# A change to a kernel

A Trainium2 kernel in raw Bass for eight cores. Each change is traced through the code before it is run; then its result is given, and at the end why.

## The inputs

From the reference program:

~~~python
D_MODEL = 1024
BATCH = 1
SEQ = 512
DEPTH = 2
CHUNK = 64
EPS = 1e-6
N_A_LAYERS = DEPTH // 2
N_B_LAYERS = DEPTH - N_A_LAYERS
SSM_EXPAND = 2
D_INNER = SSM_EXPAND * D_MODEL
SSM_HEAD_DIM = 64
N_SSM_HEADS = D_INNER // SSM_HEAD_DIM
N_SSM_GROUPS = 8
HEADS_PER_GROUP = N_SSM_HEADS // N_SSM_GROUPS
D_STATE = 128
SSM_CONV = 4
D_CONV_CH = D_INNER + 2 * N_SSM_GROUPS * D_STATE
D_IN_PROJ = D_INNER + D_CONV_CH + N_SSM_HEADS
ATT_HEAD_DIM = 64
N_Q_HEADS = D_MODEL // ATT_HEAD_DIM
N_KV_HEADS = 4
Q_PER_KV = N_Q_HEADS // N_KV_HEADS
Q_DIM = N_Q_HEADS * ATT_HEAD_DIM
KV_DIM = N_KV_HEADS * ATT_HEAD_DIM
WINDOW = 128
WINDOW_CHUNKS = WINDOW // CHUNK
D_FF = 2816
FFN_CONV = 3
kernel_name = "yoco_mamba2_swa_sink_convffn"
~~~

The reference program's inputs, by name, type and shape, before any split over the cores:

~~~text
x: float32 [1, 512, 1024]
a_norm_pre: float32 [1, 1024]
a_in_proj: float32 [1, 1024, 6176]
a_conv_w: float32 [1, 4, 4096]
a_conv_b: float32 [1, 4096]
a_dt_bias: float32 [1, 32]
a_a_log: float32 [1, 32]
a_d_skip: float32 [1, 32]
a_gate_norm: float32 [1, 2048]
a_out_proj: float32 [1, 2048, 1024]
a_norm_post: float32 [1, 1024]
kv_norm: float32 [1024]
w_kv: float32 [1024, 512]
b_kv: float32 [512]
b_norm_pre: float32 [1, 1024]
w_q: float32 [1, 1024, 1024]
b_q: float32 [1, 1024]
sinks: float32 [1, 16]
w_o: float32 [1, 1024, 1024]
b_o: float32 [1, 1024]
b_norm_post: float32 [1, 1024]
f_norm_pre: float32 [2, 1024]
f_up: float32 [2, 1024, 5632]
f_conv_w: float32 [2, 3, 5632]
f_conv_b: float32 [2, 5632]
f_down: float32 [2, 2816, 1024]
f_norm_post: float32 [2, 1024]
~~~

## The kernel

This version passes the check below. Parts that the changes do not touch are left out, as marked.

~~~python
from contextlib import ExitStack
import numpy as np
import concourse.bass as bass
from concourse import mybir
from concourse.alu_op_type import AluOpType as ALU
F32, F32R = mybir.dt.float32, mybir.dt.float32r
ACT = mybir.ActivationFunctionType
AX_X = mybir.AxisListType.X
EXP_SET = "natural_log_exp_and_others"
P = 128
CORES = 8
DM, SEQ, EPS = 1024, 512, 1e-6
KT = DM // P
DI, NG, NH = 2048, 8, 32
HG = NH // NG
SC = 128
DFF = 2816
# ... lines 18 to 25 stand in the diff
NU = NV + 2
HALO = 4
NC_ = NU + HALO
W0, WC0, V0, Q0T = SEQ - NU, SEQ - NC_, SEQ - NV, SEQ - NQ
L2 = 3 * SC - W0
CS0 = 2 * SC - 1
NCS, CW = SEQ - CS0, W0 - CS0
OUT_K = DI // P
GROUP_SLABS = 6
N_IN = NG * GROUP_SLABS
# ... lines 36 to 46 left out
FIRST_BANKS = (2, 0, 1, 7, 4, 5)
# ... lines 48 to 53 left out
PLACES, _order = [], list(range(RING))
for _n in range(N_SLABS):
# ... lines 56 to 59 left out
    PLACES.append((_place, _held[-1] if _held else None, len(_held) + 1))
    _order.append(_place)
_cols, _n = {}, 0
for _name, _count in (("a_pre", KT), ("a_conv", 4 * 32), ("a_convb", 32), ("a_gate", OUT_K), ("a_post", KT),
                      ("kvn", KT), ("b_kv", 4), ("b_pre", KT), ("b_q", KT), ("b_o", KT), ("b_post", KT),
                      ("f_pre", 2 * KT), ("f_conv", 2 * 3 * 2 * FT), ("f_convb", 2 * 2 * FT), ("f_post", 2 * KT)):
# ... lines 66 to 73 stand in the diff
    def done(self, ins):
        ins.then_inc(self.sem, 1)
        self.n += 1
    def wait(self):
        self.eng.wait_ge(self.sem, self.n)
    def link(self, ins):
        self.done(ins)
        self.wait()
def mid(ap, n):
    p, f = ap.shape
    return ap.rearrange("p (o f) -> p o f", o=1).to_broadcast([p, n, f])
def col(k, name, i):
    return k.par[:, COL[name] + i:COL[name] + i + 1]
# ... lines 87 to 94 stand in the diff
            sp.wait_ge(k.slab_used, N_IN)
        sp.dma_start(k.raw[place], k.d_slabs[n * P:(n + 1) * P, :]).then_inc(k.raw_loaded[place], 16)
    def x_tiles(*tiles):
        for c in tiles:
            sp.dma_start(k.h[:, c, :], k.d_x[:, c, :]).then_inc(k.x_loaded[c], 16)
    sp.dma_start(k.wdt[:, :], k.d_wdt).then_inc(k.wdt_loaded, 16)
    sp.dma_start(k.par[:, :], k.d_par).then_inc(k.par_loaded, 16)
# ... lines 102 to 107 left out
    sp.dma_start(k.hpar[:, :], k.d_hpar).then_inc(k.small_loaded, 16)
    sp.dma_start(k.dtmask[:, :], k.d_dtmask).then_inc(k.small_loaded, 16)
    for half in range(2):
        rows = slice(64 * half, 64 * half + 64)
        sp.dma_start(k.dskip[rows, :], k.d_dskip[half:half + 1, :].to_broadcast([64, 16])).then_inc(k.small_loaded, 16)
    for n in range(3, U0):
        slab(n)
    sp.dma_start(k.nsink[:, :], k.d_sinks.to_broadcast([NQ, 16])).then_inc(k.late_loaded, 16)
    sp.dma_start(k.amask[:, :], k.d_amask).then_inc(k.late_loaded, 16)
    sp.dma_start(k.colmask[:, :], k.d_colmask.to_broadcast([P, NQ])).then_inc(k.late_loaded, 16)
    sp.dma_start(k.rows[:, :], k.d_rows.to_broadcast([OUT, DM])).then_inc(k.late_loaded, 16)
    for n in range(U0, N_SLABS):
        slab(n)
    for half in range(2):
        sp.wait_ge(k.final_done, half + 1)
        t = slice(half * 512, (half + 1) * 512)
        sp.dma_start(k.d_out[:, t], k.down[:, half, :]).then_inc(k.stored, 16)
    sp.wait_ge(k.stored, 32)
def pool_program(k, pool):
    pool.memset(k.ones[:, :], 1.0).then_inc(k.ones_set, 1)
# ... lines 128 to 130 left out
    pool.affine_select(out=k.tri[:, :], in_=k.ones[:, :], compare_op=ALU.is_ge, fill=0.0,
                       base=0, pattern=[[1, P]], channel_multiplier=-1).then_inc(k.consts_ready, 1)
    def add_squares(t, width):
        for c in range(1, KT):
            pool.wait_ge(k.bsq_done, 16 * t + KT + c + 1)
            if c > 1:
# ... lines 137 to 167 stand in the diff
    def weights(n, c, w=P):
        return k.raw[PLACES[n][0]][:, c * w:(c + 1) * w]
    def slab(n, bank, block):
        slab_ready(n)
        for c in range(KT):
            last = block(n, c, bank)
        last.then_inc(k.slab_used, 1)
    def first_slabs(jobs, parts_done, base, also=None, skew=0):
        for step in range(KT + skew * (len(jobs) - 1)):
# ... lines 177 to 180 left out
            for j, (n, bank, block) in enumerate(jobs):
# ... lines 182 to 187 left out
                if c == KT - 1:
                    last.then_inc(k.slab_used, 1)
    pe.wait_ge(k.ones_set, 1)
    pe.wait_ge(k.consts_ready, 2)
    def keep_clock(n, bank=7, at=0):
        for _ in range(n):
            last = pe.matmul(ps[:, bank, at:at + P], k.ones[:, :], k.ones[:, :], start=True, stop=True)
        return last
    def ssd_1(g):
        p = g % 2
        pe.wait_ge(k.xbc_done, g * 4 + 2)
        if g == 0:
            pe.wait_ge(k.z_scaled, 2)
            pe.wait_ge(k.xbc_scaled, 4)
# ... lines 202 to 217 left out
        pe.matmul(ps[:, 3, L2:NU], k.bt[p][:, 3 * SC:], k.ct[p][:, L2:NU], start=True, stop=True).then_inc(k.cb_ready, 1)
    def ssd_2(g):
        pe.wait_ge(k.btok_done, g + 1)
        pe.wait_ge(k.xtok_done, g * 4 + 4)
        pe.wait_ge(k.cbm_done, g + 1)
        for c in range(3):
            out = ps[:, 4, c * 256:(c + 1) * 256] if c < 2 else ps[:, 3, 0:256]
# ... lines 225 to 231 stand in the diff
                last = pe.matmul(ps[r, 5 + j, t], k.xdt[:, c, hh * 64:hh * 64 + 64],
                                 k.csb[g % 2][:, hh, CW + t.start:CW + t.stop], start=True, stop=True)
        last.then_inc(k.ydiag_ready, 1)
    def ssd_4(g):
        pe.wait_ge(k.state_done, g + 1)
        for j, bank in enumerate((7, 4)):
            for c, t in enumerate((slice(0, L2), slice(L2, NU))):
                last = pe.matmul(ps[:, bank, t], k.hst[:, c, j * P:(j + 1) * P], k.ct[g % 2][:, t], start=True, stop=True)
        last.then_inc(k.yoff_ready, 1)
    def ssd_5(g):
        pe.wait_ge(k.gsq_added, g + 1)
        pe.matmul(ps[:, 3, 0:NU], k.ones[:, :], k.gsq[0][:, :], start=True, stop=True).then_inc(k.gate_sums_ready, 1)
# ... lines 244 to 250 stand in the diff
        g = G - 1
        for j in range(GROUP_SLABS if G < NG else 2):
            n = G * GROUP_SLABS - 2 + j
            if n < GROUP_SLABS:
                slab(n, FIRST_BANKS[n], window)
                continue
            if G == 1 and j < 5:
                pe.wait_ge(k.xbc_scaled, j - 1)
            elif j < 3:
                pe.wait_ge(k.xbc_scaled, G * 4 + j - 2)
            elif j < 5:
                pe.wait_ge(k.z_scaled, G * 2 + j - 4)
            else:
                pe.wait_ge(k.xbc_scaled, G * 4 + 1)
# ... lines 265 to 293 left out
    for G in range(1, NG + 1):
# ... lines 295 to 299 left out
    def slab_rows(n, src, width, start=False, order=range(KT), free={}):
# ... lines 301 to 466 left out
    for ct in range(CT1):
        if ct >= 3:
            pe.wait_ge(k.u1_done, ct - 2)
        for i in range(4):
# ... lines 471 to 476 left out
            last.then_inc(k.slab_used, 1)
            if n == U1 + 1:
                sum_squares(k.h1sq_done, 3)
    def down_pair(p, ct):
        for e in range(2):
            last = pe.matmul(ps[OUT * e:OUT * e + OUT, 4 + ct, :], k.f1[:, 2 * p + e, :], weights(D1 + 2 * p + e, ct, 512),
                             start=(p == 0), stop=(p == FT // 2 - 1))
            if ct:
                last.then_inc(k.slab_used, 1)
# ... lines 486 to 503 left out
        if ct == 0:
            last.then_inc(k.down_ready, 1)
# ... lines 506 to 520 stand in the diff
        return act.activation(out, out, ACT.Exp, scale=-0.5)
    act.preload_act_table_set(EXP_SET)
# ... lines 523 to 529 stand in the diff
        act.activation(k.hs[:, c, 0, :], k.h[:, c, :], ACT.Copy, scale=col(k, "a_pre", c)).then_inc(k.hi_part_done, 1)
        if c >= 2:
# ... lines 532 to 545 stand in the diff
        act.activation(k.dte[:, :], k.dta[:, :], ACT.Exp, scale=-1.0).then_inc(k.dt_exp, 1)
        act.activation(k.aneg[:, :], k.hpar[:, 1:2], ACT.Exp).then_inc(k.dt_exp, 1)
        tap0(0, 1)
        act.wait_ge(k.dt_u, 1)
# ... lines 550 to 556 stand in the diff
            act.activation(k.dtw[:, t], k.cs[:, t], ACT.Exp, scale=-1.0, bias=k.cs[:, (c + 1) * SC - 1:(c + 1) * SC]).then_inc(k.dt_exp, 1)
    def load_cs(g):
        if g >= 2:
            act.wait_ge(k.ydiag_ready, g - 1)
        rows = k.d_cs[g * HG:(g + 1) * HG, CS0:SEQ].rearrange("(o h) t -> o h t", o=1)
        act.dma_start(k.csb[g % 2][:, :, :], rows.to_broadcast([P, HG, NCS])).then_inc(k.cs_loaded[g % 2], 16)
    def tap0(G, i):
        tile = (G * 2, G * 2 + 1, G + 16, G + 24)[i]
        if G or i >= 2:
            act.wait_ge(k.xbc_done, G * 4 + i - 1)
        act.wait_ge(k.xbc_scaled, G * 4 + i + 1)
        src, dst = (k.xbc[1][:, HALO:NC_], k.cacc[1][:, 0:NU]) if i == 3 else (k.xbc[i % 2][:, :], k.cacc[i % 2][:, :])
        act.activation(dst, src, ACT.Identity, bias=col(k, "a_convb", tile), scale=col(k, "a_conv", 3 * 32 + tile)).then_inc(k.tap0_done, 1)
    def conv_silu(G, i):
# ... lines 571 to 575 left out
        act.activation(dst, k.cacc[1][:, 0:NU] if i == 3 else k.cacc[i % 2][:, :], ACT.Silu).then_inc(k.xbc_done, 1)
    def exps(g):
        act.wait_ge(k.cs_loaded[g % 2], 16 * (g // 2 + 1))
        if g >= 2:
            act.wait_ge(k.y_done, g * 2 - 2)
        for half in range(2):
            r = slice(64 * half, 64 * half + 64)
            src = k.csb[g % 2][r, :, :].rearrange("p (j e) t -> p e j t", e=2)[:, half, :, CW:NCS]
# ... lines 584 to 592 stand in the diff
            act.wait_ge(k.state_ready, g)
        act.activation(k.btok[:, :, :], ps[:, 7, 0:3 * SC].rearrange("p (c n) -> p c n", c=3), ACT.Copy).then_inc(k.btok_done, 1)
    def gate_copy(g):
# ... lines 596 to 598 left out
        act.activation(k.grstd[:, :], ps[:, 3, 0:NU], ACT.Copy).then_inc(k.gate_copied, 1)
    def gate_rstd(g):
        act.wait_ge(k.gate_copied, g + 1)
        rsqrt(k.grstd[:, :], k.grstd[:, :], scale=1.0 / (DI // NG)).then_inc(k.gate_rstd_done, 1)
    def y_squares(g):
        for j in range(2):
            act.wait_ge(k.y_done, g * 2 + j + 1)
            if j == 0 and g:
# ... lines 607 to 619 stand in the diff
            act.wait_ge(k.z_scaled, g * 2 + j + 1)
            act.activation(k.sz[:, j, :], k.sz[:, j, :], ACT.Silu).then_inc(k.z_done, 1)
        act.preload_act_table_set(EXP_SET)
# ... lines 623 to 626 left out
        if G < NG:
            load_cs(g + 1)
        if g == 0:
            b_tokens(0)
            tap0(1, 0)
            exps(0)
# ... lines 633 to 664 stand in the diff
    gate_copy(NG - 1)
    gate_rstd(NG - 1)
    def mix_squares(t, end, width):
        for m in range(KT):
            if m < KT - 1:
                act.wait_ge(k.mix_ready, (KT - 1) * t + m + 1)
            else:
                act.wait_ge(k.slab_used, end)
            act.activation(k.sqs[:, m, 0:width], ps[:, m, 0:width], ACT.Square).then_inc(k.bsq_done, 1)
        act.wait_ge(k.sq_summed, 2 * t + 1)
        rsqrt(k.rpost[:, 0:width], ps[:, 0, 256:256 + width]).then_inc(k.rstd_done, 1)
    def next_parts(t, name, off, dst, h0, width):
        for c in range(KT):
            act.wait_ge(k.h_done, KT * t + c + 1)
            act.activation(dst[:, c, :], k.h[:, c, h0:SEQ], ACT.Copy, scale=col(k, name, off + c)).then_inc(k.part_done, 1)
            act.activation(k.sqs[:, c, 0:width], k.h[:, c, h0:SEQ], ACT.Square).then_inc(k.bsq_done, 1)
        act.wait_ge(k.sq_summed, 2 * t + 2)
        rsqrt(k.rpre[:, 0:width], ps[:, 7, 0:width]).then_inc(k.rstd_done, 1)
    mix_squares(0, U0, NU)
    next_parts(0, "f_pre", 0, k.hs0, W0, NU)
    for p in range(FT):
# ... lines 686 to 689 left out
        for v in range(2):
            tile = p + v * FT
            act.activation(k.cv[q][:, v, :], k.u[q][:, v, 2:NU], ACT.Identity, bias=col(k, "f_convb", tile),
                           scale=col(k, "f_conv", 2 * 2 * FT + tile)).then_inc(k.ftap0_done, 1)
# ... lines 694 to 707 left out
    def exp_scores(u):
        act.wait_ge(k.nmax_done, u + 1)
        for i in range(4):
            act.activation(k.probs[u][:, i, :], k.probs[u][:, i, :], ACT.Exp, bias=k.nmax[u][:, i:i + 1],
                           scale=CH ** -0.5, accum_out=k.psum_[u][:, i:i + 1])
# ... lines 713 to 743 left out
    for ct in range(CT1):
# ... lines 745 to 748 left out
        for i in range(4):
            tile = 2 * ct + i % 2 + (i // 2) * FT
            last = act.activation(k.cv1[q][:, i, :], k.u1[q][:, i, 2:NQ], ACT.Identity,
                                  bias=col(k, "f_convb", 2 * FT + tile), scale=col(k, "f_conv", (3 + 2) * 2 * FT + tile))
# ... lines 753 to 756 left out
    def low_half(half):
        if half == 0:
            act.wait_ge(k.down_ready, 1)
        else:
            act.wait_ge(k.slab_used, N_SLABS)
        act.activation(k.lowd[:, half, :], ps[OUT:2 * OUT, 4 + half, :], ACT.Copy).then_inc(k.lowd_done, 1)
# ... lines 763 to 771 left out
def dve_program(k, dve):
    ps = k.ps
    own = Steps(dve, k.dve_own)
    dve.memset(k.eps[:, :], EPS).then_inc(k.eps_set, 1)
    dve.wait_ge(k.wdt_hi_done, 1)
    dve.tensor_tensor(k.wdt_lo[:, :], k.wdt[:, :], k.wdt_hi[:, :], ALU.subtract).then_inc(k.wdt_lo_done, 1)
    dve.wait_ge(k.par_loaded, 16)
    for c in range(KT):
        dve.wait_ge(k.hi_part_done, c + 1)
        dve.scalar_tensor_tensor(out=k.hs[:, c, 1, :], in0=k.h[:, c, :], scalar=col(k, "a_pre", c), in1=k.hs[:, c, 0, :],
                                 op0=ALU.mult, op1=ALU.subtract).then_inc(k.lo_part_done, 1)
        dve.wait_ge(k.sq_done, c + 1)
        if c == 0:
            dve.tensor_copy(k.acc[:, :], k.sq[0][:, :]).then_inc(k.sq_added, 1)
        else:
            dve.wait_ge(k.sq_added, c)
            dve.tensor_tensor(k.acc[:, :], k.acc[:, :], k.sq[c % 2][:, :], ALU.add).then_inc(k.sq_added, 1)
    dve.wait_ge(k.rstd_done, 1)
    def scale_xbc(G, i):
        dve.wait_ge(k.slab_used, G * GROUP_SLABS + i + 1)
        if G or i >= 2:
            dve.wait_ge(k.conv_done, G * 4 + i - 1)
            dve.wait_ge(k.tap0_done, G * 4 + i - 1)
        bank = (2, 0, 1, 2)[i] if G else FIRST_BANKS[i]
# ... lines 796 to 804 stand in the diff
        tile = (G * 2, G * 2 + 1, G + 16, G + 24)[i]
        acc, u = k.cacc[i % 2], k.xbc[i % 2]
        dve.wait_ge(k.xbc_scaled, G * 4 + i + 1)
        dve.wait_ge(k.tap0_done, G * 4 + i + 1)
        for s in (1, 2, 3):
            src, dst = (u[:, HALO - s:NC_ - s], acc[:, 0:NU]) if i == 3 else (u[:, 0:SEQ - s], acc[:, s:SEQ])
            ins = dve.scalar_tensor_tensor(out=dst, in0=src, scalar=col(k, "a_conv", (3 - s) * 32 + tile), in1=dst,
                                           op0=ALU.mult, op1=ALU.add)
            if s < 3:
                own.link(ins)
            else:
                ins.then_inc(k.conv_done, 1)
    def scale_z(g, j):
# ... lines 818 to 828 stand in the diff
        conv(0, 0)
        scale_xbc(0, 1)
        dve.wait_ge(k.dt_exp, 1)
        dve.tensor_scalar(k.dtu[:, :], k.dte[:, :], 1.0, None, ALU.add).then_inc(k.dt_u, 1)
        dve.wait_ge(k.dt_u, 1)
        own.link(dve.tensor_scalar(k.dta[:, :], k.dtu[:, :], -1.0, None, ALU.add))
        own.link(dve.tensor_tensor(k.dte[:, :], k.dte[:, :], k.dta[:, :], ALU.subtract))
    def decay_steps():
        dve.wait_ge(k.dt_exp, 3)
        own.link(dve.tensor_tensor(k.dte[:, :], k.dte[:, :], k.dtr[:, :], ALU.mult))
        own.link(dve.tensor_tensor(k.dte[:, :], k.dte[:, :], k.dtl[:, :], ALU.add))
        own.link(dve.scalar_tensor_tensor(out=k.dt_[:, :], in0=k.dtx[:, :], scalar=0.0, in1=k.dte[:, :], op0=ALU.max, op1=ALU.add))
        own.link(dve.tensor_tensor(k.dt_[:, :], k.dt_[:, :], k.dtmask[:, :], ALU.mult))
# ... lines 842 to 872 stand in the diff
        if g:
            dve.wait_ge(k.ydiag_ready, g)
        for j in range(2):
            dve.wait_ge(k.xtok_ready, g * 2 + j + 1)
            for dst, i, c0, n in ((k.xdt, 0, 2, 2), (k.xdd, 2, 0, 3)):
                h0 = g * HG + 2 * j
                w = tokv[:, c0:c0 + n, i, h0:h0 + 2].rearrange("p c (h o) -> p c h o", o=1)
                dve.tensor_tensor(dst[:, :, j * P:(j + 1) * P].rearrange("p c (h d) -> p c h d", h=2),
                                  ps[:, 5 + j, c0 * SC:(c0 + n) * SC].rearrange("p (c h d) -> p c h d", c=n, h=2),
# ... lines 882 to 890 stand in the diff
        if g:
            dve.wait_ge(k.yoff_ready, g)
        for c in (1, 2):
            w = k.dec[g % 2][:, :, c - 1:c].to_broadcast([P, HG, 64])
            before = ps[:, 4, 0:256] if c == 1 else k.hst[:, 0, :]
            own.link(dve.tensor_tensor(k.htmp[:, :].rearrange("p (h d) -> p h d", h=HG),
                                       before.rearrange("p (h d) -> p h d", h=HG), w, ALU.mult))
            added = ps[:, 4, 256:512] if c == 1 else ps[:, 3, 0:256]
            ins = dve.tensor_tensor(k.hst[:, c - 1, :], k.htmp[:, :], added, ALU.add)
# ... lines 900 to 903 left out
    def ssd_4(g):
        dve.wait_ge(k.ydiag_ready, g + 1)
        for j in range(2):
# ... lines 907 to 915 left out
            dve.tensor_tensor(k.yg[:, tile % 4, :], k.yt[j][:, :], k.sz[:, j, :], ALU.mult).then_inc(k.y_done, 1)
    def add_gate_squares(g):
        dve.wait_ge(k.gsq_done, g * 2 + 2)
        dve.tensor_tensor(k.gsq[0][:, :], k.gsq[0][:, :], k.gsq[1][:, :], ALU.add).then_inc(k.gsq_added, 1)
    def norm_y(g):
        dve.wait_ge(k.gate_rstd_done, g + 1)
# ... lines 922 to 932 stand in the diff
            dt_columns()
            scale_xbc(1, 0)
            token_columns()
        x_tokens(g)
        ssd_1(g)
# ... lines 938 to 946 stand in the diff
                scale_xbc(G, 0)
                conv(G, 0)
        ssd_3(g)
# ... lines 950 to 955 stand in the diff
            conv(G, 1)
            scale_xbc(G, 2)
            if g:
                add_gate_squares(g)
# ... lines 960 to 965 stand in the diff
    conv(0, 1)
    scale_xbc(0, 2)
# ... lines 968 to 970 left out
    for G in range(1, NG + 1):
# ... lines 972 to 974 left out
    def boundary(t, w_post, off, h0, width):
# ... lines 976 to 982 left out
        for c in range(KT):
            own.wait()
            dve.tensor_tensor(k.h[:, c, h0:SEQ], k.h[:, c, h0:SEQ], k.mix[:, c, 0:width], ALU.add).then_inc(k.h_done, 1)
# ... lines 986 to 989 left out
    def f_product(p):
# ... lines 991 to 993 left out
        dve.tensor_tensor(k.f0[:, p, :], k.cv[q][:, 0, :], k.cv[q][:, 1, :], ALU.mult).then_inc(k.f_prod_done, 1)
    for p in range(FT):
        q, b = p % 2, 2 * (p % 3)
        dve.wait_ge(k.slab_used, U0 + 2 * p + 2)
        dve.tensor_tensor(k.u[q][:, :, :], ps[:, b:b + 2, 0:NU], mid(k.rpre[:, 0:NU], 2), ALU.mult).then_inc(k.u_done, 1)
# ... lines 999 to 1001 left out
        for s in (1, 2):
            for v in range(2):
# ... lines 1004 to 1008 left out
                ins = dve.scalar_tensor_tensor(out=k.cv[q][:, v, :], in0=k.u[q][:, v, 2 - s:NU - s], scalar=w, in1=k.cv[q][:, v, :],
# ... lines 1010 to 1038 left out
        for i, bank in enumerate(SCORE_BANKS[u]):
# ... lines 1040 to 1045 left out
        own.link(dve.scalar_tensor_tensor(out=k.nmax[u][:, :], in0=k.rmax[u][:, :], scalar=-(CH ** -0.5), in1=sink, op0=ALU.mult, op1=ALU.min))
# ... lines 1047 to 1106 left out
    for ct in range(CT1):
# ... lines 1108 to 1115 left out
        for s in (1, 2):
            if s == 2:
                own.wait()
            for i in range(4):
                tile = 2 * ct + i % 2 + (i // 2) * FT
                ins = dve.scalar_tensor_tensor(out=k.cv1[q][:, i, :], in0=k.u1[q][:, i, 2 - s:NQ - s],
# ... lines 1122 to 1127 left out
    for half in range(2):
        dve.wait_ge(k.lowd_done, half + 1)
        dve.tensor_tensor(k.down[:, half, :], ps[0:OUT, 4 + half, :], k.lowd[:, half, :], ALU.add).then_inc(k.down_done, 1)
# ... lines 1131 to 1133 left out
    dve.tensor_tensor(k.ss[:, 2:3], k.ss[:, 0:1], k.ss[:, 1:2], ALU.add).then_inc(k.ss_added, 1)
    dve.wait_ge(k.residual_ready, 1)
    dve.wait_ge(k.rcol_done, 3)
    own.wait()
    for half in range(2):
        dve.scalar_tensor_tensor(out=k.down[:, half, :], in0=k.outw[:, half, :], scalar=k.rcol[:, 0:1], in1=ps[0:OUT, 6 + half, :],
                                 op0=ALU.mult, op1=ALU.add).then_inc(k.final_done, 1)
def trunk(nc, d_x, d_slabs, d_wdt, d_par, d_hpar, d_dskip, d_sinks, d_rows, d_dtmask, d_amask, d_colmask, d_out):
# ... lines 1142 to 1146 left out
    with ExitStack() as ctx:
        def sb(stack, name, shape, dt=F32):
            return stack.enter_context(nc.sbuf_tensor(name, shape, dt))
        def two(stack, name, shape, dt=F32):
            return [sb(stack, f"{name}{i}", shape, dt) for i in range(2)]
        k.h = sb(ctx, "h", [P, KT, SEQ])
        k.raw = [sb(ctx, f"raw{s}", [P, DM])[:, :] for s in range(RING)]
        k.par = sb(ctx, "par", [P, N_COLS])
        k.ones, k.ident, k.tri = (sb(ctx, x, [P, P]) for x in ("ones", "ident", "tri"))
        k.eps = sb(ctx, "eps", [P, 1])
        k.rpre = sb(ctx, "rpre", [P, SEQ])
        k.sq = two(ctx, "sq", [P, SEQ])
# ... lines 1159 to 1170 stand in the diff
                k.xdt, k.xdd = sb(s2, "xdt", [P, 2, 256]), sb(s2, "xdd", [P, 3, 256])
                k.cbm = sb(s2, "cbm", [P, NU])
                k.hst, k.htmp = sb(s2, "hst", [P, 2, 256]), sb(s2, "htmp", [P, 256])
                k.dec = two(s2, "dec", [P, HG, 2])
                k.tok = sb(s2, "tok", [P, 4 * 96])
                k.yt, k.yo = two(s2, "yt", [P, NU]), k.htmp[:, 0:NU]
                k.yg, k.grstd = sb(s2, "yg", [P, 4, NU]), sb(s2, "grstd", [P, NU])
                k.gsq = [k.sq[j][:, 0:NU] for j in range(2)]
                k.hpar, k.aneg = sb(s2, "hpar", [NH, 2]), sb(s2, "aneg", [NH, 1])
                k.dskip = sb(s2, "dskip", [P, OUT_K])
                with ExitStack() as s3:
# ... lines 1182 to 1190 stand in the diff
            k.nsink, k.amask, k.colmask = sb(st, "nsink", [NQ, 16]), sb(st, "amask", [NQ, NV]), sb(st, "colmask", [P, NQ])
            k.rpost = sb(st, "rpost", [P, NU])
            k.raw += [sb(st, f"more{i}", [P, DM])[:, :] for i in range(MORE)]
            k.sqs, k.mix = sb(st, "sqs", [P, KT, NU]), sb(st, "mix", [P, KT, NU])
# ... lines 1195 to 1219 left out
        k.ps = ctx.enter_context(nc.psum_tensor("ps", [P, 8, 512], F32))
        def sems(*names):
# ... lines 1222 to 1229 stand in the diff
            "wdt_hi_done", "wdt_lo_done", "dt_ready", "dt_scaled", "dt_exp", "dt_u", "cs_done")
        k.dtw_done, k.tok_ready, k.tok_done, k.cs_stored = sems(
# ... lines 1232 to 1239 stand in the diff
            "yoff_ready", "y_done")
        k.gsq_done, k.gsq_added, k.gate_copied, k.gate_sums_ready, k.gate_rstd_done, k.yn_done = sems(
            "gsq_done", "gsq_added", "gate_copied", "gate_sums_ready", "gate_rstd_done", "yn_done")
        k.mix_ready, k.bsq_done, k.bsq_added, k.sq_summed, k.h_done, k.part_done, k.warmed = sems(
            "mix_ready", "bsq_done", "bsq_added", "sq_summed", "h_done", "part_done", "warmed")
        k.u_done, k.ftap0_done, k.fconv_done, k.fsilu_done, k.f_prod_done = sems(
            "u_done", "ftap0_done", "fconv_done", "fsilu_done", "f_prod_done")
        k.hq_done, k.kv_scaled, k.kv_done, k.vtok_ready, k.vtok_done, k.qz_zeroed, k.qz_done = sems(
            "hq_done", "kv_scaled", "kv_done", "vtok_ready", "vtok_done", "qz_zeroed", "qz_done")
        k.scores_ready, k.masked, k.nmax_done, k.exp_done, k.probs_done, k.pt_ready, k.pta_done = sems(
            "scores_ready", "masked", "nmax_done", "exp_done", "probs_done", "pt_ready", "pta_done")
        k.o_ready, k.o_done, k.half_ready, k.mixt_done, k.osq_done, k.sq1_summed, k.rcol_done = sems(
            "o_ready", "o_done", "half_ready", "mixt_done", "osq_done", "sq1_summed", "rcol_done")
        k.h1_done, k.hs1_done, k.h1sq_done, k.u1_done, k.f1tap0_done, k.conv1_done, k.f1silu_done, k.f1_prod_done = sems(
            "h1_done", "hs1_done", "h1sq_done", "u1_done", "f1tap0_done", "conv1_done", "f1silu_done", "f1_prod_done")
        k.down_ready, k.lowd_done, k.down_done, k.residual_ready, k.ss_done, k.ss_added, k.final_done = sems(
            "down_ready", "lowd_done", "down_done", "residual_ready", "ss_done", "ss_added", "final_done")
        k.raw_loaded = [ctx.enter_context(nc.semaphore(f"raw_loaded{s}")) for s in range(RING + MORE)]
        k.ptb_done = [ctx.enter_context(nc.semaphore(f"ptb_done{i}")) for i in range(2)]
        k.cs_loaded = [ctx.enter_context(nc.semaphore(f"cs_loaded{i}")) for i in range(2)]
        k.x_loaded = [ctx.enter_context(nc.semaphore(f"x_loaded{c}")) for c in range(KT)]
        block = ctx.enter_context(nc.Block())
        @block.sync
        def _(sp):
            sp_program(k, sp)
        @block.gpsimd
        def _(pool):
            pool_program(k, pool)
        @block.tensor
        def _(pe):
            pe_program(k, pe)
        @block.scalar
        def _(act):
            act_program(k, act)
        @block.vector
        def _(dve):
            dve_program(k, dve)
def kernel(**inputs):
# ... lines 1278 to 1286 left out
    xbc = DI // P
# ... lines 1288 to 1317 left out
    for core in range(CORES):
        first = (core + 1) * OUT - SEQ
# ... lines 1320 to 1323 left out
        own = {
            "x": padded[core * OUT:core * OUT + SEQ].T.reshape(KT, P, SEQ).transpose(1, 0, 2),
            "dtmask": np.broadcast_to(within.astype(np.float32), (NH, SEQ)),
            "amask": np.where(seen, np.float32(0), np.float32(-1e30)),
            "colmask": within[Q0T:].astype(np.float32)[None],
        }
        own = {n: np.ascontiguousarray(v) for n, v in own.items()} | arrays
# ... lines 1331 to 1338 left out
~~~

## The check

Each version is built for the chip and then run in the instruction-level simulator with its race detector on. The run must end, and the outputs must be finite and agree with the reference within bounds. A version can fail by a data race, a semaphore race, a deadlock, NaN or inf, wrong values, a read of memory that it has not written, or a refusal by the build. The simulator fills memory that was never written with NaN and refuses most reads of bytes that still belong to an earlier tile.

## Change 1, to the kernel above

~~~diff
--- before.py
+++ after.py
@@ -18,8 +18,10 @@
 FT = DFF // P
 CH = 64
 RING = 6
-MORE = 18
+MORE = 16
+HALVES = 5
 EARLY = 4
+POOL_LOWS = 6
 OUT = CH
 NQ = OUT + 2
 NV = 3 * CH
@@ -66,8 +68,12 @@
     _cols[_name] = _n
     _n += _count
 COL, N_COLS = _cols, _n
+def split_order(n):
+    return n // GROUP_SLABS * 3 + n % GROUP_SLABS if n < N_IN and n % GROUP_SLABS < 3 else None
 class Core:
-    pass
+    def lo_ready(self, n):
+        i = split_order(n)
+        return (self.lo_pool, i + 1) if i < POOL_LOWS else (self.lo_dve, i - POOL_LOWS + 1)
 class Steps:
     def __init__(self, eng, sem):
         self.eng, self.sem, self.n = eng, sem, 0
@@ -87,8 +93,8 @@
 def sp_program(k, sp):
     def slab(n):
         place, before, _ = PLACES[n]
-        if before is not None and before < N_IN:
-            sp.wait_ge(k.lo_pool, before + 1)
+        if before is not None and split_order(before) is not None:
+            sp.wait_ge(*k.lo_ready(before))
         elif before is not None:
             sp.wait_ge(k.slab_used, before + 1)
         elif n == MORE0:
@@ -137,31 +143,41 @@
                 pool.wait_ge(k.bsq_added, t * (KT - 1) + c - 1)
             before = k.stream_sums[:, 0:width] if c > 1 else k.sqs[:, 0, 0:width]
             pool.tensor_tensor(k.stream_sums[:, 0:width], before, k.sqs[:, c, 0:width], ALU.add).then_inc(k.bsq_added, 1)
-    for n in range(N_IN):
-        s = n % RING
-        pool.wait_ge(k.hi_act, n + 1)
-        pool.tensor_tensor(k.wlo[s][:, :], k.raw[PLACES[n][0]], k.whi[s][:, :], ALU.subtract).then_inc(k.lo_pool, 1)
+    def window_part(c):
+        pool.wait_ge(k.x_loaded[c], 16)
+        pool.tensor_scalar(k.hw[:, c, :], k.h[:, c, WC0:SEQ], col(k, "a_pre", c), None, ALU.mult).then_inc(k.window_done, 1)
+    splits = [n for n in range(N_IN) if split_order(n) is not None]
+    for n in splits[:3]:
+        low_slab(k, pool, n)
+    pool.wait_ge(k.par_loaded, 16)
+    for c in range(KT):
+        window_part(c)
+    for n in splits[3:POOL_LOWS]:
+        low_slab(k, pool, n)
     add_squares(0, NU)
     add_squares(1, NV)
+def low_slab(k, eng, n):
+    i = split_order(n)
+    eng.wait_ge(k.hi_act, i + 1)
+    eng.tensor_tensor(k.wlo[i % HALVES][:, :], k.raw[PLACES[n][0]], k.whi[i % HALVES][:, :], ALU.subtract).then_inc(k.lo_ready(n)[0], 1)
 def pe_program(k, pe):
     ps = k.ps
     def parts(n, c, w=P):
-        s = n % RING
+        s = split_order(n) % HALVES
         return k.whi[s][:, c * w:(c + 1) * w], k.wlo[s][:, c * w:(c + 1) * w]
     def full(n, c, bank):
         wh, wl = parts(n, c)
         pe.matmul(ps[:, bank, :], wh, k.hs[:, c, 0, :], start=(c == 0), stop=False)
         pe.matmul(ps[:, bank, :], wh, k.hs[:, c, 1, :], start=False, stop=False)
         return pe.matmul(ps[:, bank, :], wl, k.hs[:, c, 0, :], start=False, stop=(c == KT - 1))
-    def split(n, c, bank, src, width, start, stop):
-        wh, wl = parts(n, c)
-        pe.matmul(ps[:, bank, 0:2 * width], wh, src, start=start, stop=False)
-        return pe.matmul(ps[:, bank, 0:width], wl, src[:, 0, :], start=False, stop=stop)
     def window(n, c, bank):
-        return split(n, c, bank, k.hs[:, c, :, WC0:SEQ], NC_, c == 0, c == KT - 1)
+        if n < GROUP_SLABS and n % GROUP_SLABS == 3:
+            pe.wait_ge(k.window_done, c + 1)
+        src = k.hw[:, c, :] if n % GROUP_SLABS == 3 else k.hw[:, c, HALO:]
+        return pe.matmul(ps[:, bank, 0:src.shape[1]], weights(n, c), src, start=(c == 0), stop=(c == KT - 1))
     def slab_ready(n):
-        if n < N_IN:
-            pe.wait_ge(k.lo_pool, n + 1)
+        if split_order(n) is not None:
+            pe.wait_ge(*k.lo_ready(n))
         else:
             place, _, held = PLACES[n]
             pe.wait_ge(k.raw_loaded[place], 16 * held)
@@ -225,7 +241,7 @@
             last = pe.matmul(out, k.btok[:, c, :], k.xdd[:, c, :], start=True, stop=True)
         last.then_inc(k.state_ready, 1)
     def ssd_3(g):
-        pe.wait_ge(k.m_done, g * 4 + 4)
+        pe.wait_ge(k.m_done, g * 2 + 2)
         for hh in range(HG):
             j, r = hh // 2, slice(64 * (hh % 2), 64 * (hh % 2) + 64)
             for c, t in enumerate((slice(0, L2), slice(L2, NU))):
@@ -244,7 +260,7 @@
     def token_columns():
         pe.wait_ge(k.dtw_done, 1)
         for c in range(4):
-            for i, src in enumerate((k.dt_, k.ncs, k.dtw)):
+            for i, src in enumerate((k.dt_, k.cs, k.dtw)):
                 last = pe.transpose(ps[:, 4, c * 96 + i * NH:c * 96 + (i + 1) * NH], src[:, c * SC:(c + 1) * SC], k.ident[0:NH, 0:NH])
         last.then_inc(k.tok_ready, 1)
     def in_proj_group(G):
@@ -506,15 +522,13 @@
 def act_program(k, act):
     ps = k.ps
     own = Steps(act, k.act_own)
-    made = [0]
-    def his(end):
-        for n in range(made[0], min(end, N_IN)):
-            if n >= RING:
-                act.wait_ge(k.slab_used, n - RING + 1)
-            place, _, held = PLACES[n]
-            act.wait_ge(k.raw_loaded[place], 16 * held)
-            act.activation(k.whi[n % RING][:, :], k.raw[place], ACT.Copy).then_inc(k.hi_act, 1)
-        made[0] = max(made[0], end)
+    def high(G, j):
+        n, i = G * GROUP_SLABS + j, 3 * G + j
+        if i >= HALVES:
+            act.wait_ge(k.slab_used, (i - HALVES) // 3 * GROUP_SLABS + (i - HALVES) % 3 + 1)
+        place, _, held = PLACES[n]
+        act.wait_ge(k.raw_loaded[place], 16 * held)
+        act.activation(k.whi[i % HALVES][:, :], k.raw[place], ACT.Copy).then_inc(k.hi_act, 1)
     def rsqrt(out, src, scale=1.0 / DM):
         n = src.shape[0]
         own.link(act.activation(out, src, ACT.Ln, bias=k.eps[0:n, :], scale=scale))
@@ -523,7 +537,7 @@
     act.wait_ge(k.eps_set, 1)
     act.wait_ge(k.wdt_loaded, 16)
     act.activation(k.wdt_hi[:, :], k.wdt[:, :], ACT.Copy).then_inc(k.wdt_hi_done, 1)
-    his(1)
+    high(0, 0)
     act.wait_ge(k.par_loaded, 16)
     for c in range(KT):
         act.wait_ge(k.x_loaded[c], 16)
@@ -532,14 +546,13 @@
             act.wait_ge(k.sq_added, c - 1)
         act.activation(k.sq[c % 2][:, :], k.h[:, c, :], ACT.Square).then_inc(k.sq_done, 1)
         if c in (1, 3):
-            his((c + 1) // 2 + 1)
-    his(RING)
+            high(0, (c + 1) // 2)
     act.wait_ge(k.small_loaded, 16 * 4)
     act.wait_ge(k.sums_ready, 1)
     rsqrt(k.rpre[:, :], ps[:, 6, :]).then_inc(k.rstd_done, 1)
     def softplus_steps():
         tap0(0, 0)
-        his(RING + 1)
+        high(1, 0)
         act.wait_ge(k.dt_scaled, 1)
         own.link(act.activation(k.dtx[:, :], k.dta[:, :], ACT.Identity, bias=k.hpar[:, 0:1]))
         own.link(act.activation(k.dta[:, :], k.dtx[:, :], ACT.Abs))
@@ -550,7 +563,7 @@
         own.link(act.activation(k.dtl[:, :], k.dtu[:, :], ACT.Ln))
         act.activation(k.dtr[:, :], k.dtl[:, :], ACT.Exp, scale=-1.0).then_inc(k.dt_exp, 1)
     def decay_sums():
-        act.wait_ge(k.cs_done, 1)
+        act.wait_ge(k.cs_done, 4)
         act.dma_start(k.d_cs, k.cs[:, :]).then_inc(k.cs_stored, 16)
         for c in range(4):
             t = slice(c * SC, (c + 1) * SC)
@@ -584,9 +597,18 @@
             act.activation(k.e2[g % 2][r, :, :], src, ACT.Exp).then_inc(k.e_done, 1)
         act.activation(k.dec[g % 2][:, :, :], k.csb[g % 2][:, :, 0:SC + 1:SC], ACT.Exp).then_inc(k.e_done, 1)
     def decays(g):
+        if g == 0:
+            act.wait_ge(k.tok_done, 1)
+        act.wait_ge(k.e_done, g * 3 + 3)
         for hh in range(HG):
-            act.wait_ge(k.seg_done, g * HG + hh + 1)
-            act.activation(k.csb[g % 2][:, hh, CW:NCS], k.csb[g % 2][:, hh, CW:NCS], ACT.Exp).then_inc(k.l_done, 1)
+            h = g * HG + hh
+            for c, t in ((2, slice(CW, CW + L2)), (3, slice(CW + L2, NCS))):
+                own.done(act.activation(k.csb[g % 2][:, hh, t], k.csb[g % 2][:, hh, t], ACT.Relu,
+                                        bias=k.tok[:, c * 96 + NH + h:c * 96 + NH + h + 1], scale=-1.0))
+        for j in range(2):
+            act.wait_ge(k.act_own, own.n - (0 if j else HG))
+            m = k.csb[g % 2][:, 2 * j:2 * j + 2, CW:NCS]
+            act.activation(m, m, ACT.Exp, scale=-1.0).then_inc(k.l_done, 1)
     def b_tokens(g):
         act.wait_ge(k.btok_ready, g + 1)
         if g:
@@ -607,13 +629,13 @@
                 act.wait_ge(k.gate_sums_ready, g)
             act.activation(k.gsq[j][:, :], k.yg[:, (g * 2 + j) % 4, :], ACT.Square).then_inc(k.gsq_done, 1)
     def in_group(G):
-        g, first = G - 1, G * GROUP_SLABS - 2 + RING
-        his(first + 1)
+        g = G - 1
+        if G + 1 < NG:
+            high(G + 1, 0)
         if g:
             gate_copy(g - 1)
         conv_silu(g, 2)
         conv_silu(g, 3)
-        his(first + 2)
         if g:
             b_tokens(g)
         for j in range(2):
@@ -633,32 +655,31 @@
         else:
             gate_rstd(g - 1)
         decays(g)
-        if G < NG:
-            if g == 0:
-                tap0(1, 1)
-            his(first + 3)
-            exps(g + 1)
-            if g:
-                tap0(G, 0)
         if G == NG:
             return
+        if g == 0:
+            tap0(1, 1)
+        exps(g + 1)
+        if g:
+            tap0(G, 0)
+        if G + 1 < NG:
+            high(G + 1, 1)
         conv_silu(G, 0)
-        his(first + 4)
         if g:
             tap0(G, 1)
         y_squares(g)
         conv_silu(G, 1)
         tap0(G, 2)
-        his(first + 5)
-        his(first + 6)
+        if G + 1 < NG:
+            high(G + 1, 2)
         tap0(G, 3)
     softplus_steps()
     conv_silu(0, 0)
     tap0(0, 2)
     conv_silu(0, 1)
-    his(RING + 2)
+    high(1, 1)
     tap0(0, 3)
-    his(RING + 4)
+    high(1, 2)
     for G in range(1, NG + 1):
         in_group(G)
     y_squares(NG - 1)
@@ -796,9 +817,7 @@
         if i == 3:
             if G:
                 dve.wait_ge(k.z_scaled, G * 2)
-            own.link(dve.tensor_tensor(k.wtmp[:, :, :], ps[:, bank, 0:2 * NC_].rearrange("p (a t) -> p a t", a=2),
-                                       mid(k.rpre[:, WC0:SEQ], 2), ALU.mult))
-            dve.tensor_tensor(k.xbc[1][:, 0:NC_], k.wtmp[:, 0, :], k.wtmp[:, 1, :], ALU.add).then_inc(k.xbc_scaled, 1)
+            dve.tensor_tensor(k.xbc[1][:, 0:NC_], ps[:, bank, 0:NC_], k.rpre[:, WC0:SEQ], ALU.mult).then_inc(k.xbc_scaled, 1)
         else:
             dve.tensor_tensor(k.xbc[i % 2][:, :], ps[:, bank, :], k.rpre[:, :], ALU.mult).then_inc(k.xbc_scaled, 1)
     def conv(G, i):
@@ -818,11 +837,8 @@
         dve.wait_ge(k.slab_used, g * GROUP_SLABS + GROUP_SLABS - 1 + j)
         if g:
             dve.wait_ge(k.y_done, g * 2)
-        dve.wait_ge(*((k.z_scaled, g * 2 + 1) if j else (k.xbc_scaled, g * 4 + 4)))
         bank = j if g else FIRST_BANKS[4 + j]
-        own.link(dve.tensor_tensor(k.wtmp[:, :, :], ps[:, bank, 0:2 * NC_].rearrange("p (a t) -> p a t", a=2),
-                                   mid(k.rpre[:, WC0:SEQ], 2), ALU.mult))
-        dve.tensor_tensor(k.sz[:, j, :], k.wtmp[:, 0, HALO:], k.wtmp[:, 1, HALO:], ALU.add).then_inc(k.z_scaled, 1)
+        dve.tensor_tensor(k.sz[:, j, :], ps[:, bank, 0:NU], k.rpre[:, W0:SEQ], ALU.mult).then_inc(k.z_scaled, 1)
     def dt_steps():
         dve.wait_ge(k.dt_ready, 1)
         dve.tensor_tensor(k.dta[:, :], ps[0:NH, 3, :], k.rpre[0:NH, :], ALU.mult).then_inc(k.dt_scaled, 1)
@@ -842,31 +858,21 @@
         own.link(dve.tensor_scalar(k.dta[:, :], k.dt_[:, :], k.aneg[:, :], -1.0, ALU.mult, ALU.mult))
         for c in range(4):
             t = slice(c * SC, (c + 1) * SC)
-            own.done(dve.tensor_tensor_scan(out=k.cs[:, t], data0=k.ones[0:NH, :], data1=k.dta[:, t], initial=0.0,
-                                            op0=ALU.mult, op1=ALU.add))
-        own.wait()
-        dve.tensor_scalar(k.ncs[:, :], k.cs[:, :], -1.0, None, ALU.mult).then_inc(k.cs_done, 1)
+            dve.tensor_tensor_scan(out=k.cs[:, t], data0=k.ones[0:NH, :], data1=k.dta[:, t], initial=0.0,
+                                   op0=ALU.mult, op1=ALU.add).then_inc(k.cs_done, 1)
     def dt_columns():
         dve.wait_ge(k.dt_exp, 7)
-        dve.wait_ge(k.cs_done, 1)
+        dve.wait_ge(k.cs_done, 4)
         dve.tensor_tensor(k.dtw[:, :], k.dtw[:, :], k.dt_[:, :], ALU.mult).then_inc(k.dtw_done, 1)
     def token_columns():
         dve.wait_ge(k.tok_ready, 1)
         dve.tensor_copy(k.tok[:, :], ps[:, 4, 0:4 * 96]).then_inc(k.tok_done, 1)
         dve.wait_ge(k.tok_done, 1)
     tokv = k.tok[:, :].rearrange("p (c i h) -> p c i h", c=4, i=3)
-    def segments(g):
-        dve.wait_ge(k.cs_loaded[g % 2], 16 * (g // 2 + 1))
-        dve.wait_ge(k.e_done, g * 3 + 3)
-        for hh in range(HG):
-            for c, t in ((2, slice(CW, CW + L2)), (3, slice(CW + L2, NCS))):
-                h = g * HG + hh
-                last = dve.tensor_scalar(k.csb[g % 2][:, hh, t], k.csb[g % 2][:, hh, t], tokv[:, c, 1, h:h + 1], 0.0, ALU.add, ALU.min)
-            last.then_inc(k.seg_done, 1)
     def ssd_1(g):
         dve.wait_ge(k.cb_ready, g + 1)
         if g:
-            dve.wait_ge(k.m_done, g * 4)
+            dve.wait_ge(k.m_done, g * 2)
         dve.tensor_tensor(k.cbm[:, 0:L2], ps[:, 3, 0:L2], k.tri[:, SC - L2:SC], ALU.mult)
         dve.tensor_tensor(k.cbm[:, L2:NU], ps[:, 3, L2:NU], k.tri[:, :], ALU.mult).then_inc(k.cbm_done, 1)
     def x_tokens(g):
@@ -882,9 +888,10 @@
                                   w.to_broadcast([P, n, 2, 64]), ALU.mult).then_inc(k.xtok_done, 1)
     def ssd_2(g):
         dve.wait_ge(k.cbm_done, g + 1)
-        for hh in range(HG):
-            dve.wait_ge(k.l_done, g * 4 + hh + 1)
-            dve.tensor_tensor(k.csb[g % 2][:, hh, CW:NCS], k.csb[g % 2][:, hh, CW:NCS], k.cbm[:, :], ALU.mult).then_inc(k.m_done, 1)
+        for j in range(2):
+            dve.wait_ge(k.l_done, g * 2 + j + 1)
+            m = k.csb[g % 2][:, 2 * j:2 * j + 2, CW:NCS]
+            dve.tensor_tensor(m, m, mid(k.cbm[:, :], 2), ALU.mult).then_inc(k.m_done, 1)
     def ssd_3(g):
         dve.wait_ge(k.state_ready, g + 1)
         dve.wait_ge(k.e_done, g * 3 + 3)
@@ -922,11 +929,12 @@
         for tile in (2 * g, 2 * g + 1):
             dve.scalar_tensor_tensor(out=k.yn[:, tile, :], in0=k.yg[:, tile % 4, :], scalar=col(k, "a_gate", tile),
                                      in1=k.grstd[:, :], op0=ALU.mult, op1=ALU.mult).then_inc(k.yn_done, 1)
+    def low(G, j):
+        if G < NG:
+            low_slab(k, dve, G * GROUP_SLABS + j)
     def in_group(G):
         g = G - 1
         scale_z(g, 0)
-        if g:
-            segments(g)
         scale_z(g, 1)
         if g == 0:
             decay_steps()
@@ -938,9 +946,9 @@
         if g == 0:
             scale_xbc(1, 1)
             conv(1, 0)
-            segments(g)
         else:
             norm_y(g - 1)
+        low(G + 1, 0)
         ssd_2(g)
         if G < NG:
             if g:
@@ -950,6 +958,7 @@
         if g and G < NG:
             scale_xbc(G, 1)
         ssd_4(g)
+        low(G + 1, 1)
         if G < NG:
             if g == 0:
                 add_gate_squares(0)
@@ -960,6 +969,7 @@
             conv(G, 2)
             scale_xbc(G, 3)
             conv(G, 3)
+            low(G + 1, 2)
     dve.wait_ge(k.small_loaded, 16 * 4)
     scale_xbc(0, 0)
     dt_steps()
@@ -1159,12 +1169,12 @@
         k.stream_sums = k.sq[0]
         with ExitStack() as st:
             with ExitStack() as s2:
-                k.whi = [sb(s2, f"whi{s}", [P, DM], F32R) for s in range(RING)]
-                k.wlo = [sb(s2, f"wlo{s}", [P, DM], F32R) for s in range(RING)]
+                k.whi = [sb(s2, f"whi{s}", [P, DM], F32R) for s in range(HALVES)]
+                k.wlo = [sb(s2, f"wlo{s}", [P, DM], F32R) for s in range(HALVES)]
                 k.hs = sb(s2, "hs", [P, KT, 2, SEQ], F32R)
                 k.xt, k.bt, k.ct = two(s2, "xt", [P, 2, SEQ]), two(s2, "bt", [P, SEQ]), two(s2, "ct", [P, NU])
                 k.cacc, k.xbc = two(s2, "cacc", [P, SEQ]), two(s2, "xbc", [P, SEQ])
-                k.wtmp = sb(s2, "wtmp", [P, 2, NC_])
+                k.hw = sb(s2, "hw", [P, KT, NC_])
                 k.sz, k.e2 = sb(s2, "sz", [P, 2, NU]), two(s2, "e2", [P, 2, NU])
                 k.csb = two(s2, "csb", [P, HG, NCS])
                 k.btok = sb(s2, "btok", [P, 3, P])
@@ -1182,9 +1192,9 @@
                     k.wdt = sb(s3, "wdt", [P, KT * NH])
                     k.wdt_hi, k.wdt_lo = (sb(s3, x, [P, KT * NH], F32R) for x in ("wdt_hi", "wdt_lo"))
                     k.acc = sb(s3, "acc", [P, SEQ])
-                    k.dtx, k.dta, k.dte, k.dtu, k.dt_, k.ncs, k.cs, k.dtmask = (
-                        sb(s3, x, [NH, SEQ]) for x in ("dtx", "dta", "dte", "dtu", "dt_", "ncs", "cs", "dtmask"))
-                    k.dtr, k.dtl, k.dtw = k.ncs, k.acc[0:NH, :], k.dtu
+                    k.dtx, k.dta, k.dte, k.dtu, k.dt_, k.dtr, k.cs, k.dtmask = (
+                        sb(s3, x, [NH, SEQ]) for x in ("dtx", "dta", "dte", "dtu", "dt_", "dtr", "cs", "dtmask"))
+                    k.dtl, k.dtw = k.acc[0:NH, :], k.dtu
                 with ExitStack() as s3:
                     k.yn = sb(s3, "yn", [P, OUT_K, NU])
             k.rows = sb(st, "rows", [OUT, DM])
@@ -1222,8 +1232,8 @@
             return [ctx.enter_context(nc.semaphore(name)) for name in names]
         k.wdt_loaded, k.par_loaded, k.small_loaded, k.late_loaded, k.stored, k.ones_set, k.consts_ready, k.eps_set = sems(
             "wdt_loaded", "par_loaded", "small_loaded", "late_loaded", "stored", "ones_set", "consts_ready", "eps_set")
-        k.hi_act, k.lo_pool, k.slab_used, k.act_own, k.dve_own = sems(
-            "hi_act", "lo_pool", "slab_used", "act_own", "dve_own")
+        k.hi_act, k.lo_pool, k.lo_dve, k.window_done, k.slab_used, k.act_own, k.dve_own = sems(
+            "hi_act", "lo_pool", "lo_dve", "window_done", "slab_used", "act_own", "dve_own")
         k.hi_part_done, k.lo_part_done, k.sq_done, k.sq_added, k.sums_ready, k.rstd_done = sems(
             "hi_part_done", "lo_part_done", "sq_done", "sq_added", "sums_ready", "rstd_done")
         k.wdt_hi_done, k.wdt_lo_done, k.dt_ready, k.dt_scaled, k.dt_exp, k.dt_u, k.cs_done = sems(
@@ -1232,8 +1242,8 @@
             "dtw_done", "tok_ready", "tok_done", "cs_stored")
         k.xbc_scaled, k.tap0_done, k.conv_done, k.xbc_done, k.z_scaled, k.z_done, k.e_done = sems(
             "xbc_scaled", "tap0_done", "conv_done", "xbc_done", "z_scaled", "z_done", "e_done")
-        k.seg_done, k.l_done, k.cb_ready, k.cbm_done, k.m_done = sems(
-            "seg_done", "l_done", "cb_ready", "cbm_done", "m_done")
+        k.l_done, k.cb_ready, k.cbm_done, k.m_done = sems(
+            "l_done", "cb_ready", "cbm_done", "m_done")
         k.btok_ready, k.btok_done, k.xtok_ready, k.xtok_done, k.state_ready, k.state_done, k.ydiag_ready = sems(
             "btok_ready", "btok_done", "xtok_ready", "xtok_done", "state_ready", "state_done", "ydiag_ready")
         k.yoff_ready, k.y_done = sems(
~~~

### Trace

Step 1. Hunks in order.
- Constants: MORE 18 to 16, HALVES=5, POOL_LOWS=6.
- `split_order`, `lo_ready`: only slabs with n%6 < 3 below 48 are split; two counters, `lo_pool` and `lo_dve`.
- SP: the reload wait follows the split.
- Pool: lows 0,1,2, eight `hw` parts, lows 6,7,8.
- PE: `window` multiplies fp32 `raw` by `hw`; `slab_ready`; `m_done` is 2 per group; `cs` is transposed in place of `ncs`.
- ACT: `high(G, j)`; `cs_done` 4; `decays` with Relu; order of `in_group`.
- DVE: scaling without `wtmp`; scans increment `cs_done`; `segments` gone; `ssd_2` in pairs; `low`.
- Allocation: 10 half tiles, `hw` for `wtmp`, own `dtr`; semaphore names.

Step 2. Numbering. Slabs 0,1,2,6,7,8,12 give i=0..6. ACT issues high(0,0), (0,1) at c=1, (0,2) at c=3, then (1,0), (1,1), (1,2), then G+1 in each group: i rises by one, so `hi_act >= i+1` names the right slab. Pool makes i=0..5. DVE's first is low(2,0), n=12, i=6, target `lo_dve` 1. The last is n=44, i=23, target 18: six groups of three. At G=7 `high` is skipped and `low(8, j)` returns. The counts agree.

Step 3. Can a half slot be overwritten early? i=5 takes slot 0 and waits `slab_used >= 1`. i=7 takes slot 2 and waits 3 (slab 2). i=8 takes slot 3 and waits 7 (slab 6, i=3). i=23 waits for i=18, slab 36, value 37. PE has then read both halves, so the earlier low has ended too. The new `wlo` writer waits on `hi_act`, behind the same wait.

Step 4. Raw ring. Slab 6 waits `lo_pool` 1; that subtraction followed `hi_act`, so both readers of raw slab 0 are done. Slab 9 has an unsplit predecessor and waits `slab_used` 4, after PE's read of slab 3. Early output slabs behind 42 wait on `lo_dve`, i=21, value 16. The placement lines 56 to 59 are left out; six input places in rotation fit the rest.

Step 5. Do the new in-order waits close a cycle? ACT starts group G with high(G+1,0), slab 6G+6. SP first issues 6G+5, which needs `slab_used >= 6G`, so PE must finish both z slabs before `conv_silu(g, 2)`. The old code needed only the first z slab there. Would PE need `conv_silu` between them? PE's `ssd_1(0)` waits `z_scaled` 2, so it cannot stand before the second z slab. The inputs of those slabs are `xbc_scaled` 4G-2 and 4G-1, produced in the previous DVE group. The interleaving at lines 265 to 293 is left out, so other placements cannot be read. The printed lines show no cycle.

Step 6. Rest of a middle group, G=3, g=2. DVE's low(4,0) needs high(4,0), which ACT did first. `ssd_2(2)` needs decays(2), before anything of group 4. ACT's exps(3) needs `y_done` 4, from the prior group. tap0(3,0) needs `scale_xbc(3,0)`, which DVE runs after `ssd_2`. high(4,1) needs raw slab 25, whose predecessor 19 was lowered in group 2, and `slab_used` 15. `low(4, 1)` follows `ssd_4`, whose inputs do not need it. high(4,2) waits `slab_used` 19, slab 18, already scaled by DVE. low(4,2) comes last. Each producer precedes its consumer.

Step 7. Start. Pool's first three lows need `hi_act` 3; ACT reaches it after `sq_added`, which needs DVE only. The window parts then need `par_loaded` and x. PE's slab 3 waits `window_done` c+1. Slabs 4, 5 and later read `hw` without a wait, but on the queue after slab 3, whose waits covered all eight parts. Its call is in omitted lines, yet z slabs 4 and 5 begin group 1. Pool's `h` and `par` reads are SBUF, so its port restriction is not met.

Step 8. Window shapes. NU=194, NC_=198, W0=318, WC0=314. `hw[:, c, HALO:]` is 194 wide and meets `rpre[:, W0:SEQ]`. The C slab is 198 wide and meets `rpre[:, WC0:SEQ]`. Both operands are fp32 and the output sits inside one bank. Dropping the `wtmp` waits leaves no shared scratch; `sz` keeps `y_done`, `xbc[1]` keeps `conv_done` and `tap0_done`.

Step 9. Decay values. Before: min(cs_t - cs_s, 0), then exp. Now Relu(-cs_t + cs_s), then exp of its negative: equal. The bias column `c*96 + NH + h` is the middle block, now transposed from `cs`. Each scan increments `cs_done`; waiting for 4 covers all, and `dtw_done` carries that to PE. Relu is filler in every table set by the Trainium skill's ScalarE activation page, so EXP_SET serves.

Step 10. In-place hazard: `dec` reads columns 0 and 128 of `csb`, and Relu overwrites 128. `act.wait_ge(k.e_done, g * 3 + 3)` orders that. CW=63, L2=66, so the spans are 63..129 and 129..257. Eight Relus per group; the j=0 exp waits `own.n - 4`, the four for heads 0 and 1. The Trainium skill's PSUM page calls the ScalarE queue strict FIFO; all increments come from that one engine in sequence, so the partial count names the first four. `tok_done` is waited for at g=0, and its producer needs only work ahead of `decays(0)`.

Step 11. Consumers. `l_done` 2g+1 and 2g+2 feed two products of [P, 2, 194]; `m_done` ends at 2g+2, which PE awaits. The `cbm` rewrite waits 2g. `load_cs` waits `ydiag_ready`, behind every access to the old `csb`. `dtr` no longer shares with `ncs`, and no printed reader of `ncs` remains.

Step 12. Overlay. The late small tiles take about 6,000 bytes, and 16 slabs end at about 71,550. Halves plus `hs` are 40960 + 32768 = 73728, so early slabs cover only memory dead at `slab_used` 48. `sqs` and `mix` reach about 83,970, over the `hs` tail, `xt` and part of `bt`, finished before the output sums are complete. The s2 scope shrinks by about 3,450 bytes. RING+MORE is 22, and each of the FT=22 down slabs is held until its own ct=1 matmul releases it.

Step 13. Weighing. No printed line gives a fault. The riskiest new access is the in-place Relu over `csb`, closed by `act.wait_ge(k.e_done, g * 3 + 3)` and the `act_own` waits. The remaining risk is a cycle through the unseen PE interleaving of step 5. The forecast is a pass.

Verdict before the run: it passes the check (chance of passing: 83 in 100).

### Result

The version passed the check. It also gave the right result on a Trainium2 chip.

## Why change 1 passed

A near version failed with a data race:

~~~text
RaceCondition: Single-core race (core 0)
WRITE(csb0) without proper synchronization with prior op READ(csb0) which is Activation instruction #52, but this WRITE is only synchronized with Activation instructions through #47.
Prior Instruction I-3626 : ACT Activation wait:S[cs_loaded0]>=16 out=[dt.float32@e20_set:[[388, 64], [1, 388]]] in=[dt.float32@csb0_set+63:[[1028, 64], [514, 2], [1, 194]], 0, 1, 0] func=ActivationFunctionType.Exp  update:S[e_done]++1
[cut]
~~~

From that version to this one (the hunks that bear on the fault; 5 others are left out):

~~~diff
--- before.py
+++ after.py
@@ -600,9 +600,14 @@
         if g == 0:
             act.wait_ge(k.tok_done, 1)
+        act.wait_ge(k.e_done, g * 3 + 3)
         for hh in range(HG):
             h = g * HG + hh
             for c, t in ((2, slice(CW, CW + L2)), (3, slice(CW + L2, NCS))):
-                last = act.activation(k.csb[g % 2][:, hh, t], k.csb[g % 2][:, hh, t], ACT.Exp, bias=k.tok[:, c * 96 + NH + h:c * 96 + NH + h + 1])
-            last.then_inc(k.l_done, 1)
+                own.done(act.activation(k.csb[g % 2][:, hh, t], k.csb[g % 2][:, hh, t], ACT.Relu,
+                                        bias=k.tok[:, c * 96 + NH + h:c * 96 + NH + h + 1], scale=-1.0))
+        for j in range(2):
+            act.wait_ge(k.act_own, own.n - (0 if j else HG))
+            m = k.csb[g % 2][:, 2 * j:2 * j + 2, CW:NCS]
+            act.activation(m, m, ACT.Exp, scale=-1.0).then_inc(k.l_done, 1)
     def b_tokens(g):
         act.wait_ge(k.btok_ready, g + 1)
~~~

The easiest place to break is the in-place rewrite of `csb`. `exps(g)` reads columns `CW:NCS` into `e2`, and reads columns 0 and 128 into `dec`. `decays(g)` then overwrites 63 to 256 on the same engine. In the kernel before change 1, DVE's `segments` did the first overwrite, behind `dve.wait_ge(k.e_done, g * 3 + 3)`, and ACT waited on `seg_done`. The change removes that path, and `act.wait_ge(k.e_done, g * 3 + 3)` in `decays` takes over its order.

The near version lacks this line. Its message names the read: an Exp with `in` at `csb0_set+63`, shape [2, 194], `update:S[e_done]++1`, Activation #52. That is `exps`, g=0 (`cs_loaded0` at 16), half 0 (start column 63). The unnamed write is likely the first in-place Exp of `decays(0)`, synchronized only through #47. `tok_done` was its only wait there, and it covers older ACT work, not the reads in `exps`. With three `e_done` increments per group, the wait for 3g+3 covers all of them.

The deciding rule comes from the message: issue order on ACT does not count as ordering a read before an overwrite. The new Relu-to-Exp pair, a write before a read, is also ordered by a semaphore, through `act.wait_ge(k.act_own, own.n - (0 if j else HG))`.

The trace in hindsight. The forecast was right. Step 10 decided it: it named the `e_done` wait, though only for the `dec` read; the near run caught the `e2` read behind the same line.

Step 6 is false in "before anything of group 4": ACT issues `high(4, 0)` ahead of `decays(2)`, as the same step says. Step 7 is false in "which needs DVE only": `sq_added` also needs `par_loaded`, the x loads and ACT's `hi_part_done` and `sq_done`. The recounted semaphore targets hold.

Steps 4, 5, 7 and 12 leaned on left-out lines. The result settles that no cycle forms in the interleaving doubted in step 5.

To carry over. When a change moves the first in-place overwrite of a buffer onto the engine that also reads it, check that a wait or an explicit drain ahead of the new writer covers every one of those reads, since the detector does not accept issue order on ACT.
